# A change to a kernel

A Trainium2 kernel in raw Bass. Each change is traced through the code before it is run; then its result is given, and at the end why.

## The inputs

From the reference program:

~~~python
D_MODEL = 1024
BATCH = 1
SEQ = 512
DEPTH = 1
CHUNK = 64
Q_BLOCK = 128
MEM_LEN = 256
SB_HEADS = 8
SB_HEAD_DIM = 64
SB_W = SB_HEADS * SB_HEAD_DIM
RET_HEADS = 8
RET_QK_DIM = 64
RET_V_DIM = 128
RET_QK_W = RET_HEADS * RET_QK_DIM
RET_V_W = RET_HEADS * RET_V_DIM
ROPE_BASE = 10000.0
IN_SPLITS = (SB_W, SB_W, SB_W, RET_QK_W, RET_QK_W, RET_V_W, RET_V_W, D_MODEL, D_MODEL)
IN_W = sum(IN_SPLITS)
X_HEADS = 4
X_HEAD_DIM = D_MODEL // X_HEADS
N_EXPERTS = 32
TOP_K = 4
D_FF = D_MODEL
SWIGLU_LIMIT = 7.0
SWIGLU_ALPHA = 1.702
EXPERT_BLOCK = 128
NORM_EPS = 1e-5
kernel_name = "hybrid_stickbreak_retention_xattn_moe"
_drawn_inputs = setup_inputs
def setup_inputs(seed: int = 0) -> dict:
    key = jax.random.key(seed)
    ks = jax.random.split(key, 20)
    f32 = jnp.float32
    def w(k, shape, fan_in):
        return jax.random.normal(k, shape, f32) * fan_in ** -0.5
    def gain(k, shape):
        return 1.0 + 0.02 * jax.random.normal(k, shape, f32)
    L = DEPTH
    return {
        "x": jax.random.normal(ks[0], (BATCH, SEQ, D_MODEL), f32),
        "mem": jax.random.normal(ks[1], (BATCH, MEM_LEN, D_MODEL), f32),
        "g_mix": gain(ks[2], (L, D_MODEL)),
        "w_in": w(ks[3], (L, D_MODEL, IN_W), D_MODEL),
        "w_sb_o": w(ks[4], (L, SB_W, D_MODEL), SB_W),
        "w_ret_o": w(ks[5], (L, RET_V_W, D_MODEL), RET_V_W),
        "w_mix_out": w(ks[6], (L, D_MODEL, D_MODEL), D_MODEL),
        "g_xattn": gain(ks[7], (L, D_MODEL)),
        "g_mem": gain(ks[8], (L, D_MODEL)),
        "w_cq": w(ks[9], (L, D_MODEL, D_MODEL), D_MODEL),
        "w_ckv": w(ks[10], (L, D_MODEL, 2 * D_MODEL), D_MODEL),
        "w_co": w(ks[11], (L, D_MODEL, D_MODEL), D_MODEL),
        "g_moe": gain(ks[12], (L, D_MODEL)),
        "w_router": w(ks[13], (L, D_MODEL, N_EXPERTS), D_MODEL),
        "b_router": 0.01 * jax.random.normal(ks[14], (L, N_EXPERTS), f32),
        "w_exp_in": w(ks[15], (L, N_EXPERTS, D_MODEL, 2 * D_FF), D_MODEL),
        "b_exp_in": 0.01 * jax.random.normal(ks[16], (L, N_EXPERTS, 2 * D_FF), f32),
        "w_exp_out": w(ks[17], (L, N_EXPERTS, D_FF, D_MODEL), D_FF),
        "b_exp_out": 0.01 * jax.random.normal(ks[18], (L, N_EXPERTS, D_MODEL), f32),
        "g_final": gain(ks[19], (D_MODEL,)),
    }
def setup_inputs(seed=0):
    import zlib
    import numpy as np
    out = dict(_drawn_inputs(seed))
    spreads = {}
    factors = {'g_xattn': 3.022,
     'g_mem': 4.384,
     'b_exp_in': 37.054,
     'b_exp_out': 42.805,
     'g_final': 8.027,
     'g_moe': 5.034,
     'b_router': 7.202}
    for name, (base, spread) in spreads.items():
        noise = np.random.default_rng([zlib.crc32(name.encode()), seed]).standard_normal(out[name].shape)
        drawn = base * np.exp(spread * noise) if base else spread * noise
        out[name] = __import__('jax').numpy.asarray(drawn.astype(out[name].dtype))
    for name, factor in factors.items():
        out[name] = (out[name] * factor).astype(out[name].dtype)
    return out
~~~

## The kernel

This version passes the check below. Parts that the changes do not touch are left out, as marked.

~~~python
import itertools
from contextlib import ExitStack
import numpy as np
import concourse.bass as bass
from concourse import mybir
ALU = mybir.AluOpType
ACT = mybir.ActivationFunctionType
F32 = mybir.dt.float32
F32R = mybir.dt.float32r
BF16 = mybir.dt.bfloat16
U32 = mybir.dt.uint32
AX = mybir.AxisListType
P = 128
T = 512
TT = T // P
# ... lines 16 to 22 left out
NE = 32
# ... lines 24 to 29 left out
GR = 3
CAP = 32 * GR
SMALL = 15
BIG = NE - SMALL
CYCLE = (3, 2)
# ... lines 35 to 38 left out
OVER = (T * TOPK - 1) // CAP
# ... lines 40 to 51 left out
SILU_MAX = float(np.float32(ALPHA * LIMIT / (1.0 + np.exp(-ALPHA * LIMIT))))
# ... lines 53 to 68 left out
def groups(p):
    return GR if p < 2 else CYCLE[p % 2]
# ... lines 71 to 95 left out
class Joined:
    def __init__(self, first, rest, n):
        self.first, self.rest, self.n = first, rest, n
    def __getitem__(self, at):
        p, k, cut = at
        return (self.first if k < self.n else self.rest)[p, k, cut]
# ... lines 102 to 122 left out
def layer_kernel(nc, x, mem, w_in, w_sb_o, w_ret_o, w_mix_out, w_cq, w_ckv, w_co,
                 g_moe, w_router, b_router, w_exp_in, b_exp_in, w_exp_out, b_exp_out, g_final, gains,
                 c_mats, c_rot, c_dec, c_tok, out):
    slabs, DENSE, outs_total = lay_slabs()
    assert DENSE % RAW == 0
    DP = 2 * DENSE
    with ExitStack() as ctx:
        def sb(name, shape, dt=F32):
            return ctx.enter_context(nc.sbuf_tensor(name, shape, dt))
        def sem(name):
            return ctx.enter_context(nc.semaphore(name))
        dense = ExitStack()
        def early(name, shape, dt=F32):
# ... lines 136 to 142 stand in the diff
        ps = ctx.enter_context(nc.psum_tensor("ps", [P, 8, 512], F32))
        op2 = early("op2", [P, 4096], F32R)
        raw = early("raw", [P, RAW, CH])
        wh = early("wh", [P, SPL, PC], F32R)
        wl = early("wl", [P, SPL, PC], F32R)
        oph = early("oph", [P, KT * T], F32R)
        opl = early("opl", [P, KT * T], F32R)
        acts = early("acts", [P, 3072], F32R)
        bias = early("bias", [P, BC], F32R)
        bsel = early("bsel", [P, P], F32R)
        dense.close()
        ring = sb("ring", [P, EC, CH])
        moe = sb("moe", [P, 5120 + 4 * CH])
        bias_f = moe[:, 8192:8192 + 3 * D]
        bias_b = sb("bias_b", [P, 2 * D + D], BF16)
        sel_c = sb("sel_c", [P, 3, 32], BF16)
# ... lines 159 to 200 left out
        before, ones, iota, exp_rows = (mats2[:, n, :] for n in range(4))
# ... lines 202 to 205 left out
        logit_t = spare[:, 256:768]
        ss_more = xmax
        at = 12928
        names = {}
        for name, n in (("top", 32), ("topi", 32), ("idxf", 16), ("gate", 16), ("gsum", 4), ("grec", 4), ("nmax", 4),
                        ("oh", 512), ("sel", 128), ("slot", 128), ("cnt", 32), ("slots", TT * NC), ("brt", 32), ("tabi", 32),
                        ("nov", 1), ("tokf", 2 * TT), ("key", 32), ("ord", 32), ("shift", 32),
                        ("dense", TT * NE), ("parts", 3 * TT * NE // 2)):
            names[name] = w_(at, n)
            at += n
        assert at <= 15104
        square = (logit_t, names["oh"], names["slots"][:, 0:512])
        w_rt = spare[:, 0:256].rearrange("p (k n) -> p k n", k=KT)
        top = names["top"].rearrange("p (t n) -> p t n", t=TT)
        topi = names["topi"].bitcast(U32).rearrange("p (t n) -> p t n", t=TT)
# ... lines 221 to 235 stand in the diff
        sel = names["sel"].rearrange("p (t e) -> p t e", t=TT)
        slot = names["slot"].rearrange("p (t e) -> p t e", t=TT)
        slots = names["slots"].rearrange("p (t c) -> p t c", t=TT)
        table = names["tabi"][0:1, :].bitcast(U32)
        order = names["ord"][0:1, :].bitcast(U32)
        n_over = names["nov"][0:1, :].bitcast(U32)
        larger = moe[:, 1792:1792 + NE * NE].rearrange("p (e f) -> p e f", e=NE)
        holder = moe[0:1, 2816:2816 + NE * NE].rearrange("p (e f) -> p e f", e=NE)
        place = moe[:, 3840:3840 + NE]
        order_f = moe[0:1, 3904:3904 + NE]
        OB = (BLK - 1) * NE
        ov_ex, ov_pos, ov_c = (names["oh"][0:1, OB * n:OB * n + OB] for n in range(3))
# ... lines 248 to 253 left out
        tok_row, tok_acc = ([buf[0:1, at + CAP * b:at + CAP * b + CAP].bitcast(U32) for b in range(2)]
                            for buf, at in ((moe, 768), (spare, 960)))
        y_cols = spare[:, 0:GR * 256]
        def act_t(g):
            return m_(3328, g * 256).rearrange("p (h j s n) -> p h j s n", h=2, j=g, s=4)
        glu_s = m_(1792, GR * 256).rearrange("p (j a n) -> p j a n", j=GR, a=2)
        act_n = m_(2560, GR * 256).rearrange("p (j a n) -> p j a n", j=GR, a=2)
        y_sb = m_(4096, GR * 256).rearrange("p (j n) -> p j n", j=GR)
        pick = m_(4864, TT * CAP // 2).bitcast(BF16).rearrange("p (t n) -> p t n", t=TT)
        pick_f = m_(4096, TT * CAP).rearrange("p (t n) -> p t n", t=TT)
# ... lines 264 to 315 left out
        bias_turn, at_made, at_kept, y_kept, order_ready = (
            sem(n) for n in ("bias_turn", "at_made", "at_kept", "y_kept", "order_ready"))
        f_last = sem("f_last")
        yt_made, yt_kept, acc_done, acc_pool, acc_step, acc_zero, row_kept = (
            sem(n) for n in ("yt_made", "yt_kept", "acc_done", "acc_pool", "acc_step", "acc_zero", "row_kept"))
        rows_saved, back_done, over_used = (sem(n) for n in ("rows_saved", "back_done", "over_used"))
        found_out, spread_done, now_ready = (sem(n) for n in ("found_out", "spread_done", "now_ready"))
# ... lines 323 to 345 left out
        def expert_chunk(e, c):
            if c < W1:
                return w_exp_in[0, bass.ds(e, 1), c * P:(c + 1) * P, :].rearrange("o p n -> p (o n)")
            q = c - W1
            return w_exp_out[0, bass.ds(e, 1), 2 * P * q:2 * P * q + 2 * P, :].rearrange("o (p a) n -> p (o a n)", a=2)
# ... lines 351 to 390 left out
        def load_some(engine, row, at):
            return nc.values_load_multi_w_load_instructions(
                row[:, bass.ds(at, 8)], engines=[engine], min_val=0, max_val=T - 1,
                skip_runtime_bounds_check_because="the row is clamped to the last token when it is written")[1]
        def pool_copies(n):
            return sum(2 * groups(k) for k in range(1, n + 1))
        def add_columns(engine, add, row, g, lo, hi, wait=None):
            columns = y_cols[:, 0:g * 256].rearrange("p (h j s n) -> p s h j n", h=2, j=g, s=4)
            for s in range(lo, hi, 8):
                for i, token in enumerate(load_tokens(engine, row, s)):
                    if wait is not None and s + i:
                        wait(s + i)
                    at = acc_t[:, :, bass.ds(token, 1)].rearrange("p (s h) n -> p s h n", h=2)
                    j, n = divmod(s + i, 32)
                    ins = add(at, at, columns[:, :, :, j, n:n + 1], ALU.add)
# ... lines 406 to 410 left out
        def _(sp):
# ... lines 412 to 436 left out
            def expert_at(n):
                return sp.value_load(order[0:1, bass.ds(n, 1)], min_val=0, max_val=NE - 1)
# ... lines 439 to 471 left out
            with sp.If(n > 0):
                with sp.Fori(0, OVER) as j:
                    with sp.If(j < n):
                        b = sp.value_load(table[0:1, bass.ds(j, 1)], min_val=0, max_val=OB - 1)
# ... lines 476 to 486 left out
        def _(pool):
            pool.dma_start(ident, c_mats[0]).then_inc(in_mats, 16)
# ... lines 489 to 511 left out
            for r in range(3):
                rows = slice(32 * r, 32 * r + 32)
                pool.dma_start(bias_f[rows, 0:2 * D], b_exp_in[0]).then_inc(in_bias, 16)
                pool.dma_start(bias_f[rows, 2 * D:3 * D], b_exp_out[0]).then_inc(in_bias, 16)
# ... lines 516 to 538 left out
            def expert_at(n):
                return pool.value_load(order[0:1, bass.ds(n, 1)], min_val=0, max_val=NE - 1)
            def bias_of(dst, e):
                nc.gpsimd.tensor_copy(dst, exp_rows[0:96, bass.ds(e, 1)].to_broadcast([96, 32])).then_inc(sel_ready, 1)
            def bias_on(old, e=None):
                bias_of(sel_old, old)
# ... lines 545 to 547 left out
            def copy_part(b, g):
                with pool.Fori(2 * g, 4 * g) as eight:
                    for i, token in enumerate(load_some(mybir.EngineType.Pool, tok_row[b], eight * 8)):
                        ins = nc.gpsimd.tensor_copy(x_t(g, b)[:, :, bass.ds(eight * 8 + i, 1)], h_cols[:, :, bass.ds(token, 1)])
                    ins.then_inc(x_pool, 1)
            def add_rows(n, g, b, first=None):
                pool.wait_ge(row_kept, n + 1)
# ... lines 555 to 557 left out
                pool.sem_inc(bias_turn, 1)
                columns = y_cols[:, 0:g * 256].rearrange("p (h j s n) -> p s h j n", h=2, j=g, s=4)
                first = 32 * g - 32 if first is None else first
                for j in range(first // 32, g):
                    with pool.Fori(max(first - 32 * j, 0) // 8, 4) as eight:
                        for i, token in enumerate(load_some(mybir.EngineType.Pool, tok_acc[b], eight * 8 + 32 * j)):
                            at = acc_t[:, :, bass.ds(token, 1)].rearrange("p (s h) n -> p s h n", h=2)
                            ins = nc.gpsimd.tensor_tensor(at, at, columns[:, :, :, j, bass.ds(eight * 8 + i, 1)], ALU.add)
                        ins.then_inc(acc_pool, 1)
            pool.wait_ge(row_ready, 2)
            copy_part(1, groups(1))
            pool.wait_ge(order_ready, 1)
            def step(p, i, old, e):
                pool.wait_ge(sel_used, p + 1)
                pool.sem_inc(bias_turn, 1)
                bias_on(old, e)
                pool.wait_ge(row_ready, p + 3)
                pool.sem_inc(bias_turn, 1)
# ... lines 576 to 578 left out
            add_rows(0, groups(0), 0)
            step(2, 0, expert_at(2), expert_at(3))
            add_rows(1, groups(1), 1)
# ... lines 582 to 593 left out
            add_rows(NE - 2, CYCLE[0], 0, CAP // 2)
# ... lines 595 to 598 left out
            with pool.If(n > 0):
                with pool.Fori(0, OVER) as j:
                    with pool.If(j < n):
                        b = pool.value_load(table[0:1, bass.ds(j, 1)], min_val=0, max_val=OB - 1)
# ... lines 603 to 606 left out
                        pool.sem_inc(bias_turn, 1)
                        copy_part(0, GR)
        @block.scalar
        def _(act):
# ... lines 611 to 643 left out
            def operand_hi(dst, n0, tiles, cols, gain=None, first_tr=0, first=0, banks=(4, 5, 6, 7)):
                for k in range(first, tiles):
# ... lines 646 to 828 left out
            def copy_part(b, g):
                with act.Fori(0, 2 * g) as eight:
                    for i, token in enumerate(load_some(mybir.EngineType.Activation, tok_row[b], eight * 8)):
                        ins = nc.scalar.activation(x_t(g, b)[:, :, bass.ds(eight * 8 + i, 1)], h_cols[:, :, bass.ds(token, 1)], ACT.Copy)
                    ins.then_inc(x_act, 1)
            def y_cols_keep(n, g, over=False):
# ... lines 835 to 838 left out
                act.sem_inc(bias_turn, 1)
                nc.scalar.activation(y_cols[:, 0:g * 256].rearrange("p (h n) -> p h n", h=2), ps[:, 6:8, 0:g * P], ACT.Copy).then_inc(yt_kept, 1)
            def gate_silu(n, g, first=False):
                act.wait_ge(lin_ready, n + 1)
                if not first:
# ... lines 844 to 850 left out
            def y_evict(n, g, down_end):
                act.wait_ge(now_ready, n + 1)
                act.wait_ge(w_used, down_end)
                for j in range(g):
                    a = j % 2 * 256
                    ins = nc.scalar.activation(y_sb[:, j, :], ps[:, 4 + j // 2, a:a + 256], ACT.Copy, scale=gate_now[:, j:j + 1])
                ins.then_inc(y_kept, 1)
            for k in range(KT):
                act.wait_ge(xt_made, k // 4 + 1)
                nc.scalar.activation(x_t(groups(0), 0)[:, k, :], ps[:, 6 + k // 4, k % 4 * CAP:(k % 4 + 1) * CAP], ACT.Copy,
                                     scale=g_moe_c[:, k:k + 1]).then_inc(xt_kept, 1)
            act.wait_ge(row_ready, 2)
            copy_part(1, groups(1))
            gate_silu(0, groups(0), first=True)
            act_keep(0, groups(0))
            act.wait_ge(row_ready, 3)
            copy_part(0, CYCLE[0])
            gate_silu(1, groups(1))
            y_evict(0, groups(0), DOWNS)
            act_keep(1, groups(1))
            y_cols_keep(0, groups(0))
            act.wait_ge(row_ready, 4)
            copy_part(1, CYCLE[1])
            def step(p, i, before, more=True):
# ... lines 875 to 877 left out
                if more:
                    y_cols_keep(p - 1, before)
                    act.wait_ge(row_ready, p + 3)
                    act.sem_inc(bias_turn, 1)
# ... lines 882 to 892 left out
            step(2, 0, groups(1))
# ... lines 894 to 899 left out
            def last_square(t, more=0):
                rows = o_sb[:, t, :] if more else ps[:, 2 * t:2 * t + 2, :].rearrange("p a n -> p (a n)")
                nc.scalar.activation(m_(0, D), rows, ACT.Square,
# ... lines 903 to 911 left out
            with act.If(n > 0):
                act.preload_act_table_set("silu_and_others")
                with act.Fori(0, OVER) as j:
                    with act.If(j < n):
                        act.wait_ge(row_ready, j + (NE + 1))
                        act.sem_inc(bias_turn, 1)
                        copy_part(0, GR)
                        gate_silu(j + NE, GR)
                        act_keep(j + NE, GR)
                        y_evict(j + (NE - 1), GR, j * EC + (LAST + EC))
                        y_cols_keep(j + (NE - 1), GR, over=True)
# ... lines 923 to 927 left out
        def _(dve):
# ... lines 929 to 955 left out
            def operand_lo(dst, hi, n0, tiles, cols, gain=None, first=0, banks=(4, 5, 6, 7)):
                for k in range(first, tiles):
# ... lines 958 to 1017 left out
            def decayed(h):
# ... lines 1019 to 1021 left out
                for kb in range(4):
# ... lines 1023 to 1027 left out
                    for b in range(2, n // P):
                        ins = nc.vector.scalar_tensor_tensor(
                            scores[:, h % 2, OFFA[kb] + b * P:OFFA[kb] + b * P + P], ps[:, 4 + kb, b * P:b * P + P],
                            float(np.exp(LOG_DECAY[h] * P * (b - 1))), decay[:, h % 2, P:2 * P], ALU.mult, ALU.mult)
# ... lines 1032 to 1060 left out
            def bias_rest(part):
                rows = slice(0, 64 - 32 * part)
                dve.wait_ge(b_hi, part + 1)
                nc.vector.tensor_tensor(bias_f[rows, :], bias_f[rows, :], bias_b[rows, :], ALU.subtract).then_inc(b_lo, 1)
# ... lines 1065 to 1135 left out
                    v = res[:, t, n * 512:(n + 1) * 512]
                    return nc.vector.tensor_tensor(v, ps[:, t, :], v, ALU.add)
                take(f"co{n}", add_res)
            dve.wait_ge(n_sq, 18)
            chain(nc.vector.tensor_tensor(ss, ss, ss_more, ALU.add))
            chain.wait()
            chain(nc.vector.tensor_scalar(rstd, ss, 1.0 / D, EPS, ALU.mult, ALU.add))
            chain.wait()
            nc.vector.reciprocal(rstd, rstd).then_inc(n_inv, 1)
            dve.wait_ge(n_sqrt, 7)
            dve.wait_ge(in_moe, 48)
            for t in range(TT):
# ... lines 1148 to 1156 stand in the diff
                chain(nc.vector.scalar_tensor_tensor(logit[:, t, :], ps[:, 1, t * NE:(t + 1) * NE], rstd[:, t:t + 1],
                                                     names["brt"], ALU.mult, ALU.add))
            chain.wait()
            for t in range(TT):
                chain(nc.vector.max(top[:, t, :], logit[:, t, :]))
            chain.wait()
            nc.vector.tensor_scalar(names["nmax"].rearrange("p (t o) -> p t o", o=1), top[:, :, 0:1], -1.0, None,
                                    ALU.mult).then_inc(route_done, 1)
            for t in range(TT):
                chain(nc.vector.max_index(topi[:, t, :], top[:, t, :], logit[:, t, :]))
            chain.wait()
            chain(nc.vector.tensor_copy(idxf, topi[:, :, 0:TOPK]))
            chain.wait()
            iota_b = iota[:, 0:NE].unsqueeze(1).unsqueeze(1).to_broadcast([P, TT, TOPK, NE])
            chain(nc.vector.tensor_tensor(oh, iota_b, idxf.unsqueeze(3).to_broadcast([P, TT, TOPK, NE]), ALU.is_equal))
# ... lines 1172 to 1183 left out
            def choose(c, g):
                nc.vector.tensor_tensor(pick[:, :, 0:32 * g], iota[:, 0:32 * g].unsqueeze(1).to_broadcast([P, TT, 32 * g]),
                                        slots[:, :, bass.ds(c, 1)].to_broadcast([P, TT, 32 * g]), ALU.is_equal).then_inc(pick_ready, 1)
            def expert_at(n):
                return dve.value_load(order[0:1, bass.ds(n, 1)], min_val=0, max_val=NE - 1)
            nc.vector.tensor_tensor(pick_f, iota[:, 0:CAP].unsqueeze(1).to_broadcast([P, TT, CAP]),
                                    slots[:, :, 0:1].to_broadcast([P, TT, CAP]), ALU.is_equal).then_inc(pick_ready, 1)
# ... lines 1191 to 1195 left out
            chain(nc.vector.scalar_tensor_tensor(unselected, sel, 0.0, unselected, ALU.is_equal, ALU.mult))
# ... lines 1197 to 1206 left out
            chain(nc.vector.tensor_tensor(oh2, oh, gate.unsqueeze(3).to_broadcast([P, TT, TOPK, NE]), ALU.mult))
            chain.wait()
            chain(nc.vector.tensor_reduce(gate_te, oh2.rearrange("p t k e -> p t e k"), AX.X, ALU.add))
            chain.wait()
            chain(nc.vector.tensor_copy(gate_parts[:, 0], gate_te))
            chain.wait()
            chain(nc.vector.tensor_tensor(gate_rest, gate_te, gate_parts[:, 0], ALU.subtract))
            chain.wait()
            chain(nc.vector.tensor_copy(gate_parts[:, 1], gate_rest))
            chain.wait()
            chain(nc.vector.tensor_tensor(gate_rest, gate_rest, gate_parts[:, 1], ALU.subtract))
            chain.wait()
# ... lines 1219 to 1248 stand in the diff
                dve.wait_ge(acc_done, n)
                dve.wait_ge(acc_pool, n * 4)
                dve.sem_inc(bias_turn, 1)
                columns = y_cols[:, 0:g * 256].rearrange("p (h j s n) -> p s h j n", h=2, j=g, s=4)
                last = (32 * g - 32 if last is None else last) - 8
                for j in range(last // 32 + 1):
                    if last > 32 * j:
                        with dve.Fori(0, min(last - 32 * j, 32) // 8) as eight:
                            for i, token in enumerate(load_some(mybir.EngineType.DVE, tok_acc[b], eight * 8 + 32 * j)):
                                at = acc_t[:, :, bass.ds(token, 1)].rearrange("p (s h) n -> p s h n", h=2)
                                nc.vector.tensor_tensor(at, at, columns[:, :, :, j, bass.ds(eight * 8 + i, 1)], ALU.add)
                add_columns(mybir.EngineType.DVE, nc.vector.tensor_tensor, tok_acc[b], g, last, last + 8).then_inc(acc_done, 1)
            key, shift = names["key"], names["shift"]
            chain(nc.vector.scalar_tensor_tensor(key, names["cnt"], float(NE), iota[:, 0:NE], ALU.mult, ALU.subtract))
            chain.wait()
            for e in range(2):
                chain(nc.vector.tensor_scalar(key[:, e:e + 1], key[:, e:e + 1], float((4 - 2 * e) * T * NE), None, ALU.add))
# ... lines 1266 to 1270 left out
            index(0, groups(0), 0, first=True)
            choose_with(1, 1, groups(1))
            chain.wait()
            chain(nc.vector.tensor_tensor(holder, iota[0:1, 0:NE].unsqueeze(2).to_broadcast([1, NE, NE]),
                                          place[0:1, :].unsqueeze(1).to_broadcast([1, NE, NE]), ALU.is_equal))
# ... lines 1276 to 1286 left out
            chain(nc.vector.tensor_scalar(shift, place, float(BIG), float(CAP - LOW), ALU.is_ge, ALU.mult))
# ... lines 1288 to 1290 left out
            for j in range(1, BLK):
                chain(nc.vector.tensor_scalar(slots[:, :, j * NE:(j + 1) * NE], slot, -1.0 - CAP * j, None, ALU.add))
            chain.wait()
            index(1, groups(1), 1)
            third = expert_at(2)
            choose_with(third, third, CYCLE[0])
            def overflow():
# ... lines 1298 to 1300 left out
                for j in range(BLK - 1):
                    chain(nc.vector.tensor_scalar(ov_ex[:, j * NE:(j + 1) * NE], cnt[0:1, :], float(CAP * (j + 1)), None, ALU.is_gt))
# ... lines 1303 to 1305 left out
                chain(nc.vector.tensor_scalar(ov_c[:, P:OB], iota[0:1, 0:OB - P], float(P), None, ALU.add))
# ... lines 1307 to 1310 left out
                for a, b in ((0, 6), (6, 12), (12, 18), (18, OVER)):
                    ov_eq = spare[0:1, 0:(b - a) * OB].rearrange("p (i c) -> p i c", i=b - a)
                    shape = [1, b - a, OB]
                    chain(nc.vector.tensor_tensor(ov_eq, ov_pos.unsqueeze(1).to_broadcast(shape),
                                                  ov_tab[:, a:b].unsqueeze(2).to_broadcast(shape), ALU.is_equal))
# ... lines 1316 to 1323 left out
            def swiglu(n, g, up_end, first=False):
                dve.wait_ge(w_used, up_end)
                if not first:
# ... lines 1327 to 1332 left out
            swiglu(0, groups(0), UP0, first=True)
            keep_row(0, groups(0), 0)
            index(2, CYCLE[0], 0, rows=1)
# ... lines 1336 to 1338 left out
            swiglu(1, groups(1), EC + UPS)
            keep_row(1, groups(1), 1)
            index(3, CYCLE[1], 1, rows=2)
            fifth = expert_at(4)
            choose_with(fifth, fifth, CYCLE[0])
            now(0, groups(0))
            def turn(p, i, done, g):
                add_rows(p - 2, done, i)
                swiglu(p, CYCLE[i], p * EC + UPS)
                keep_row(p, CYCLE[i], i, p - 1)
                index(p + 2, CYCLE[i], i, rows=p + 1)
# ... lines 1350 to 1352 left out
            turn(2, 0, groups(0), groups(1))
            turn(3, 1, groups(1), CYCLE[0])
            with dve.Fori(2, CYCLES - 1) as m:
                for i in range(2):
                    turn(m * 2 + i, i, CYCLE[i], CYCLE[1 - i])
            turn(NE - 4, 0, CYCLE[0], CYCLE[1])
            add_rows(NE - 5, CYCLE[1], 1)
            swiglu(NE - 3, CYCLE[1], (NE - 3) * EC + UPS)
            keep_row(NE - 3, CYCLE[1], 1, NE - 4)
            index(NE - 1, CYCLE[1], 1, rows=NE - 2)
            now(NE - 4, CYCLE[0], NE - 4)
            last = expert_at(NE - 1)
            for h in range(2):
                ins = nc.vector.tensor_tensor(pick_l[:, :, h, :], pick[:, :, 0:LOW], gate_te[:, :, bass.ds(last, 1)].to_broadcast([P, TT, LOW]),
                                              ALU.mult)
# ... lines 1368 to 1377 stand in the diff
            n = dve.value_load(n_over, min_val=0, max_val=OVER)
            def last_rstd(t, more=0):
                dve.wait_ge(n_sq, 19 + t + more)
                chain(nc.vector.tensor_scalar(rstd[:, t:t + 1], ss[:, t:t + 1], 1.0 / D, EPS, ALU.mult, ALU.add))
                chain.wait()
                nc.vector.reciprocal(rstd[:, t:t + 1], rstd[:, t:t + 1]).then_inc(n_inv, 1)
            def last_norm(t, more=0):
                dve.wait_ge(n_sqrt, 8 + t + more)
                rows = o_sb[:, t, :] if more else ps[:, 2 * t:2 * t + 2, :].rearrange("p a n -> p (a n)")
                nc.vector.scalar_tensor_tensor(o_sb[:, t, :], rows, rstd[:, t:t + 1], g_fin_b,
                                               ALU.mult, ALU.mult).then_inc(f_last, 1)
            dve.wait_ge(in_gfin, 16)
# ... lines 1390 to 1394 left out
            with dve.If(n > 0):
# ... lines 1396 to 1400 left out
                with dve.Fori(0, OVER) as j:
                    with dve.If(j < n):
                        b = dve.value_load(table[0:1, bass.ds(j, 1)], min_val=0, max_val=OB - 1)
                        choose_with(b + NE, b % NE, GR)
                        index(j + NE, GR, 0)
                        now(j + (NE - 1), GR, j + NE)
                        swiglu(j + NE, GR, j * EC + (LAST + W1))
# ... lines 1408 to 1410 left out
                        dve.sem_inc(bias_turn, 1)
                        add_columns(mybir.EngineType.DVE, nc.vector.tensor_tensor, tok_row[0], GR, 0, CAP,
                                    lambda s, j=j: dve.wait_ge(acc_step, j * (CAP - 1) + s)).then_inc(acc_done, 1)
# ... lines 1414 to 1422 left out
        def _(pe):
# ... lines 1424 to 1427 left out
            def project(name, oh_, ol_, ready=None, meanwhile={}, free={}):
                s = slabs[name]
                for c in range(2 * s.chunks):
# ... lines 1431 to 1433 left out
                    for t in range(s.tiles):
# ... lines 1435 to 1439 left out
                        for a in range(2):
# ... lines 1441 to 1443 left out
                            first, last = k == 0, k == 4 * s.chunks - 1
                            o = ps[:, t, 0:s.cols]
                            cut = slice(t * P, (t + 1) * P)
                            if s.kind == "T":
                                ins = three(o, w_h[:, a, cut], w_l[:, a, cut], oh_[:, k, :], ol_[:, k, :], first, last)
                            else:
                                ins = three(o, oh_[:, k, cut], ol_[:, k, cut], w_h[:, a, :], w_l[:, a, :], first, last)
# ... lines 1451 to 1456 left out
            def transposes(src, tiles, n0, ks=range(KT)):
                for k in ks:
                    if n0 + k >= 4:
                        pe.wait_ge(op_lo, n0 + k - 3)
                    for t in range(tiles):
                        ins = nc.tensor.transpose(ps[:, 4 + k % 4, t * P:(t + 1) * P], src[:, t, k * P:(k + 1) * P], ident)
                    ins.then_inc(tr_done, 1)
            pe.wait_ge(in_mats, 16)
            for t in range(TT):
                pe.wait_ge(n_xs, t + 1)
                for k in range(KT):
                    ins = nc.tensor.transpose(ps[:, X_BANK[k], t * P:(t + 1) * P], x_nat[:, t, k * P:(k + 1) * P], ident)
# ... lines 1469 to 1502 left out
            def less_soft(u):
                p, kb = UNITS[u]
                pe.wait_ge(soft_lo, u + 1)
                for hh in range(2):
                    for b in range(3, kb - 1, -1):
                        n = T - P * b
                        for part in soft_parts(hh, b):
                            ins = nc.tensor.matmul(ps[:, 2 * (u % RING) + hh, P * (b - kb):P * (b - kb) + n],
                                                   neg_from_r if b == kb else neg_ones_r, part, start=False, stop=True,
                                                   skip_group_check=True)
                ins.then_inc(zc_done, 1)
            def pair_out(u):
# ... lines 1515 to 1521 left out
                for hh in range(2):
                    a = p * P + 64 * hh
                    ins = nc.tensor.matmul(ps[64 * hh:64 * hh + 64, 6, kb * P:T], v_sb[:, kb, a:a + 64], wts[:, u % RING, hh, 0:n],
                                           start=(kb == 3), stop=(kb == 0), tile_position=(0, 64 * hh), skip_group_check=True)
# ... lines 1526 to 1596 left out
            for u in range(XH * TT + 5):
# ... lines 1598 to 1605 left out
                if 2 <= u < XH * TT + 2:
# ... lines 1607 to 1610 left out
                    for m in range(MT):
                        ins = nc.tensor.transpose(ps[:, 4 + v % 2, m * P:(m + 1) * P], prob[:, v % 4, m * P:(m + 1) * P], ident)
# ... lines 1613 to 1616 left out
            def router_transposes(half):
                for t in range(TT):
                    pe.wait_ge(tile_out["dve"], slabs[f"co{half}"].out0 + t + 1)
                    for k in range(4 * half, 4 * half + 4):
                        ins = nc.tensor.transpose(ps[:, ROUTER_BANK[k], t * P:(t + 1) * P], res[:, t, k * P:(k + 1) * P], ident)
                        if t == TT - 1:
                            ins.then_inc(ht_done, 1)
            def router_product(half):
                if half == 0:
                    pe.wait_ge(rt_ready, 1)
                for k in range(4 * half, 4 * half + 4):
                    pe.wait_ge(ht_out, 4 if half == 0 else k + 1)
                    j = NE * (k % 4)
                    ins = nc.tensor.matmul(ps[j:j + NE, 4, :], w_rt[:, k, :], acc_t[:, k, :], start=(k < 4),
                                           stop=(k >= 4), tile_position=(0, j), skip_group_check=True)
# ... lines 1632 to 1642 left out
            def column_turn(k):
                for t in range(TT):
                    ins = nc.tensor.transpose(ps[:, COLUMN_BANK[k], t * P:(t + 1) * P], h_nat[:, t, k * P:(k + 1) * P], ident)
# ... lines 1646 to 1649 left out
            pe.wait_ge(rank_in, 1)
            for t in range(TT):
                for b in range(t + 1):
                    nc.tensor.matmul(ps[:, 2, t * NE:(t + 1) * NE], before_b if b == t else ones_b, sel_b[:, b, :],
                                     start=(b == 0), stop=(b == t))
            for b in range(TT):
                ins = nc.tensor.matmul(ps[:, 1, 0:NE], ones_b, sel_b[:, b, :], start=(b == 0), stop=(b == TT - 1))
            ins.then_inc(rank_done, 1)
            def index(n, g, first=False):
                pe.wait_ge(pick_ready, n + 2)
                if not first:
                    pe.wait_ge(found_out, n)
# ... lines 1662 to 1682 stand in the diff
                pe.wait_ge(y_kept, ys)
                for h in range(2):
                    for j in range(g):
                        ins = nc.tensor.transpose(ps[:, 6 + h, j * P:(j + 1) * P], y_sb[:, j, h * P:(h + 1) * P], ident)
                ins.then_inc(yt_made, 1)
            def back_turn(t, ks=range(KT)):
                for k in ks:
                    ins = nc.tensor.matmul(ps[:, 2 * t + k // 4, k % 4 * P:(k % 4 + 1) * P], acc_t[:, k, t * P:(t + 1) * P], ident,
                                           start=(k % 4 == 0), stop=True, skip_group_check=True)
                return ins
            def act_turn(n, g, columns=None):
                pe.wait_ge(act_ready, n + 1)
# ... lines 1695 to 1699 left out
                for h in range(2):
                    for j in range(g):
                        ins = nc.tensor.transpose(ps[:, 6 + h, j * P:(j + 1) * P], act_n[:, j, h, :], ident)
# ... lines 1703 to 1711 left out
            def up(n, g, sel, first=False, over=None, between={}):
                if not first:
                    pe.wait_ge(x_act, pool_copies(n) if over is None else over * (2 * GR) + (pool_copies(NE - 1) + 2 * GR))
                    pe.wait_ge(x_pool, pool_copies(n) if over is None else over * (2 * GR) + (pool_copies(NE - 1) + 2 * GR))
# ... lines 1716 to 1718 left out
                for j in range(g):
                    for s in range(4):
                        ins = nc.tensor.matmul(ps[32 * s:32 * s + 32, j, :], sel_now, b_in[:, s, :, :], start=True, stop=False,
                                               tile_position=(0, 32 * s), skip_group_check=True)
                if first:
                    ins.then_inc(sel_used, 1)
                xt = x_t(g, 0 if over is not None else n % 2)
                for k in range(KT):
                    if first:
                        pe.wait_ge(xt_kept, k + 1)
                    w = chunk_in(None if over is not None else up_chunk(n, k), over, k).rearrange("p (g s n) -> p s g n", g=2, s=4)
                    for j in range(g):
                        for s in range(4):
                            ins = nc.tensor.matmul(ps[32 * s:32 * s + 32, j, :], xt[:, k, 32 * j:32 * j + 32], w[:, s, :, :],
                                                   start=False, stop=(k == KT - 1), tile_position=(0, 32 * s), skip_group_check=True)
# ... lines 1734 to 1738 left out
            def down(n, g, sel, first=False, over=None):
                pe.wait_ge(at_kept, n + 1)
                if not first:
                    pe.wait_ge(y_kept, n)
                pe.wait_ge(sel_ready, sel)
                for j in range(g):
                    for s in range(4):
                        ins = nc.tensor.matmul(y_bank(s, j), sel_old, b_out[:, s, :], start=(j % 2 == 0), stop=False,
                                               tile_position=(0, 32 * s), skip_group_check=True)
                ins.then_inc(sel_used, 1)
                at = act_t(g)
                for q in range(W2):
                    w = chunk_in(None if over is not None else down_chunk(n, q), over, W1 + q).rearrange("p (a s n) -> p a s n", a=2, s=4)
                    for a in range(2):
                        for j in range(g):
                            for s in range(4):
                                ins = nc.tensor.matmul(y_bank(s, j), at[:, a, j, q, :], w[:, a, s, :], start=False,
                                                       stop=(q == W2 - 1 and a == 1), tile_position=(0, 32 * s),
                                                       skip_group_check=True)
                    ins.then_inc(w_used, 1)
            def last_down(between={}):
# ... lines 1760 to 1763 left out
                for h in range(2):
                    for j in range(2):
                        ins = nc.tensor.matmul(bank(h, j), sel_last, bias_b[0:96, 2 * D + 512 * h:2 * D + 512 * h + 512], start=True,
                                               stop=False, tile_position=(0, 64 * h + 32 * j), skip_group_check=True)
                ins.then_inc(sel_used, 1)
                at = act_t(2)
                for q in range(W2):
                    w = chunk_in(down_chunk(NE - 1, q)).rearrange("p (a h n) -> p a h n", a=2, h=2)
                    for a in range(2):
                        for h in range(2):
                            for j in range(2):
                                ins = nc.tensor.matmul(bank(h, j), at[:, a, j, q, :], w[:, a, h, :], start=False,
                                                       stop=(q == W2 - 1 and a == 1), tile_position=(0, 64 * h + 32 * j),
                                                       skip_group_check=True)
# ... lines 1778 to 1780 left out
            def gates_turn():
# ... lines 1782 to 1784 left out
                for t in range(TT):
                    ins = nc.tensor.transpose(ps[:, 2, t * P:(t + 1) * P], pick_l[:, t, :, :].rearrange("p h n -> p (h n)"), ident)
                ins.then_inc(gl_made, 1)
            def own_rows(t):
                for h in range(2):
                    rows = slice(64 * h, 64 * h + 64)
                    ins = nc.tensor.matmul(ps[:, 2 * t + h, :], gate_l[rows, t * P:(t + 1) * P], y_last[rows, :],
                                           start=False, stop=True, skip_group_check=True)
                return ins
            def tile_back(t):
# ... lines 1795 to 1797 left out
                elif t == 1:
# ... lines 1799 to 1801 left out
                    pe.wait_ge(now_ready, NE - 1)
# ... lines 1803 to 1807 left out
                column_turn(k)
            pe.wait_ge(pick_ready, 1)
            for k in range(KT):
                for t in range(TT):
                    ins = nc.tensor.matmul(ps[:, 6 + k // 4, k % 4 * CAP:(k % 4 + 1) * CAP], h_nat[:, t, k * P:(k + 1) * P], pick_f[:, t, :],
                                           start=(t == 0), stop=(t == TT - 1))
                if k % 4 == 3:
                    ins.then_inc(xt_made, 1)
            pe.wait_ge(b_hi, 3)
            pe.wait_ge(ht_out, 2 * KT)
            pe.wait_ge(tok_ready, 1)
            up(0, groups(0), 1, first=True, between={0: lambda: index(0, groups(0), first=True), 3: lambda: index(1, groups(1))})
# ... lines 1820 to 1832 stand in the diff
                act_turn(p, CYCLE[i], p - 1)
            for p in range(2, NE - 2):
# ... lines 1835 to 1841 stand in the diff
                pe.wait_ge(yt_kept, NE - 2)
                y_turn(NE - 2, CYCLE[0], NE - 1, NE - 1)
            up(NE - 1, CYCLE[1], 2 * NE - 1, between={0: rows_turn})
            tile_back(1)
            act_turn(NE - 1, CYCLE[1], NE - 1)
            tile_back(0)
            last_down({0: lambda: tile_back(2)})
            back_turn(TT - 1, range(KT // 2))
            pe.wait_ge(y_kept, NE)
            for t in range(TT):
                if t == TT - 1:
                    back_turn(t, range(KT // 2, KT))
                own_rows(t).then_inc(own_done, 1)
            pe.wait_ge(route_done, 2)
            n = pe.value_load(n_over, min_val=0, max_val=OVER)
            with pe.If(n > 0):
                pe.wait_ge(rows_saved, TT)
# ... lines 1859 to 1865 stand in the diff
                        y_turn(j + (NE - 1), GR, j + (NE + 1), j + (NE + 1))
                pe.wait_ge(acc_done, n + (NE - 1))
                for t in range(TT):
                    back_turn(t).then_inc(back_done, 1)
V_PIECES = (0, 1, 2, 3, 4, 5, 6)
V_DONE = (0, 2, 4, 6)
R_PIECES = (7, 9, 10, 12, 14, 16, 17, 18)
R_DONE = (9, 12, 16, 18)
SPLIT_AT = {1: (5, 6), 7: (6, 7), 8: (7, 8), 10: (8, 9), 12: (9, 10), 18: (10, 13)}
OFF = {3: 0, 2: 128, 1: 384, 0: 768}
OFFA = {0: 0, 1: 512, 2: 896, 3: 1152}
X_BANK = (4, 5, 0, 1, 2, 3, 6, 7)
# ... lines 1878 to 1903 left out
~~~

## The check

Each version is built for the chip and then run in the instruction-level simulator with its race detector on. The run must end, and the outputs must be finite and agree with the reference within bounds. A version can fail by a data race, a semaphore race, a deadlock, NaN or inf, wrong values, a read of memory that it has not written, or a refusal by the build. The simulator fills memory that was never written with NaN and refuses most reads of bytes that still belong to an earlier tile. The race detector takes semaphore waits and drains, with what follows from them, as order. Queue order serves between TensorE's matmuls and transposes, except in the row-tile case below; on another engine it does not order a compute instruction's write after an earlier compute instruction's read, whatever the distance. It also counts as data races, when nothing orders them, two engines on one PSUM bank and 32-partition quadrant, reads included; two matmuls from different row tiles of one tiling mode into one bank and quadrant; and two Pool instructions in which different Q7 cores both read or both write the same 16 partitions, the cores being counted from each operand's start partition. A wait on an engine's compute instruction covers its earlier compute instructions. Most reads of SBUF or PSUM bytes last written under another tensor's name are refused, padding included.

## Change 1, to the kernel above

~~~diff
--- before.py
+++ after.py
@@ -136,7 +136,7 @@
             return dense.enter_context(nc.sbuf_tensor(name, shape, dt))
         ident = sb("ident", [P, P])[:, :]
         small = sb("small", [P, 100])
-        spare = sb("spare", [P, 12 * CAP + 40])
+        spare = sb("spare", [P, 12 * CAP + 32])
         with nc.sbuf_tensor("wend", [P, 4, PC], F32R) as wend_:
             wend = wend_
         work = sb("work", [P, 15360])
@@ -221,15 +221,16 @@
         idxf = names["idxf"].rearrange("p (t n) -> p t n", t=TT)
         gate = names["gate"].rearrange("p (t n) -> p t n", t=TT)
         at = 12 * CAP
-        for name, n in (("column", 3 * TT), ("found", 2 * 3 * 2), ("gate_now", GR), ("tokv", TT)):
+        for name, n in (("column", 4 * TT), ("parts_of", 1), ("gate_now", GR), ("tokv", TT)):
             names[name] = spare[:, at:at + n]
             at += n
         gate_te = names["dense"].rearrange("p (t e) -> p t e", t=TT)
         gate_parts = names["parts"].bitcast(BF16).rearrange("p (c t e) -> p c t e", c=3, t=TT)
         gate_rest = moe[:, 2304:2304 + TT * NE].rearrange("p (t e) -> p t e", t=TT)
         unselected = moe[:, 2432:2432 + TT * NE].rearrange("p (t e) -> p t e", t=TT)
-        column = names["column"].bitcast(BF16).rearrange("p (t c v) -> p t c v", t=TT, v=2)
-        found = names["found"][0:CAP, :].rearrange("p (b r v) -> p b r v", b=2, v=2)
+        column = names["column"].bitcast(BF16).rearrange("p (t c v) -> p t c v", t=TT, c=2)
+        parts_of = names["parts_of"]
+        found, found_old = (spare[32:35, at:at + 2 * CAP].rearrange("p (b n) -> p b n", b=2) for at in (768, 960))
         gate_now = names["gate_now"]
         oh = names["oh"].rearrange("p (t k e) -> p t k e", t=TT, k=TOPK)
         oh2 = moe[:, 1792:2304].rearrange("p (t k e) -> p t k e", t=TT, k=TOPK)
@@ -1148,9 +1149,9 @@
                 nc.vector.tensor_scalar(h_nat[:, t, :], res[:, t, :], rstd[:, t:t + 1], None, ALU.mult).then_inc(nat_ready, 1)
             tok_f = names["tokf"].rearrange("p (t c) -> p t c", t=TT)
             tok_v = names["tokv"].rearrange("p (t o) -> p t o", o=1)
-            nc.vector.memset(found, 0.0)
-            nc.vector.memset(column[:, :, 2, 0], 0.0)
-            nc.vector.tensor_copy(column[:, :, 0:2, 0], tok_f)
+            nc.vector.memset(column[:, :, 1, 2], 0.0)
+            nc.vector.tensor_scalar(parts_of, ident[:, 32:33], 0.0, None, ALU.is_equal)
+            nc.vector.tensor_copy(column[:, :, :, 0], tok_f)
             chain(nc.vector.scalar_tensor_tensor(tok_v, tok_f[:, :, 0:1], 2.0 * T + 1.0, tok_f[:, :, 1:2], ALU.add, ALU.add))
             dve.wait_ge(lg_done, 1)
             for t in range(TT):
@@ -1219,30 +1220,29 @@
             chain(nc.vector.tensor_copy(gate_parts[:, 2], gate_rest))
             chain.wait()
             def choose_with(c, e, g):
-                nc.vector.tensor_copy(column[:, :, :, 1:2], gate_parts[:, :, :, bass.ds(e, 1)].rearrange("p c t o -> p t c o"))
+                nc.vector.tensor_copy(column[:, :, :, 1:2], gate_parts[:, 0:2, :, bass.ds(e, 1)].rearrange("p c t o -> p t c o"))
+                nc.vector.tensor_copy(column[:, :, 0, 2:3], gate_parts[:, 2, :, bass.ds(e, 1)])
                 choose(c, g)
             choose_with(0, 0, groups(0))
             def index(n, g, b, first=False, rows=None):
                 dve.wait_ge(idx_done, n + 1)
                 if rows is not None:
                     dve.wait_ge(row_kept, rows)
-                nc.vector.tensor_scalar(tok_row[b][:, 0:32 * g], ps[0:1, 3, 64:64 + 32 * g], float(2 * T), float(T - 1),
+                nc.vector.tensor_scalar(tok_row[b][:, 0:32 * g], ps[32:33, 3, 64:64 + 32 * g], float(2 * T), float(T - 1),
                                         ALU.add, ALU.min).then_inc(row_ready, 1)
-                if not first:
-                    dve.wait_ge(found_out, n)
-                    nc.vector.tensor_copy(found[:, b, 0:2, :], found[:, 1 - b, 1:3, :])
-                nc.vector.tensor_copy(found[0:32 * g, b, 2, :], ps[0:32 * g, 3, 0:2]).then_inc(found_out, 1)
+                nc.vector.tensor_copy(found[:, b, 0:32 * g], ps[32:35, 3, 64:64 + 32 * g]).then_inc(found_out, 1)
             def keep_row(n, g, b, added=None):
                 dve.wait_ge(row_ready, n + 1)
                 if added is not None:
                     dve.wait_ge(acc_pool, added * 4)
-                nc.vector.tensor_copy(tok_acc[b][:, 0:32 * g], tok_row[b][:, 0:32 * g]).then_inc(row_kept, 1)
+                nc.vector.tensor_copy(tok_acc[b][:, 0:32 * g], tok_row[b][:, 0:32 * g])
+                dve.wait_ge(found_out, n + 1)
+                nc.vector.tensor_copy(found_old[:, b, 0:32 * g], found[:, b, 0:32 * g]).then_inc(row_kept, 1)
             def now(n, g, used=None):
                 dve.wait_ge(spread_done, n + 1)
                 if used is not None:
                     dve.wait_ge(y_kept, used)
-                spread = ps[:, 3, 8:8 + 2 * g].rearrange("p (j v) -> p j v", v=2)
-                nc.vector.tensor_copy(gate_now[:, 0:g], spread[:, :, 1]).then_inc(now_ready, 1)
+                nc.vector.tensor_copy(gate_now[:, 0:g], ps[:, 3, 8:8 + g]).then_inc(now_ready, 1)
             def add_rows(n, g, b, last=None):
                 dve.wait_ge(row_kept, n + 1)
                 dve.wait_ge(yt_kept, n + 1)
@@ -1368,10 +1368,10 @@
             ins.then_inc(pickl_ready, 1)
             add_rows(NE - 4, CYCLE[0], 0)
             swiglu(NE - 2, CYCLE[0], (NE - 2) * EC + UPS)
+            keep_row(NE - 2, CYCLE[0], 0, NE - 3)
             now(NE - 3, CYCLE[1], NE - 3)
             now(NE - 2, CYCLE[0], NE - 2)
             add_rows(NE - 3, CYCLE[1], 1)
-            keep_row(NE - 2, CYCLE[0], 0, NE - 3)
             add_rows(NE - 2, CYCLE[0], 0, CAP // 2)
             swiglu(NE - 1, CYCLE[1], DP + up_chunk(NE - 1, W1))
             dve.wait_ge(route_done, 2)
@@ -1662,21 +1662,20 @@
                     pe.wait_ge(row_ready, n)
                 for t in range(TT):
                     for c in range(2):
-                        nc.tensor.matmul(ps[0:1, 3, 64:64 + 32 * g], column[:, t, c, 0:1], pick[:, t, 0:32 * g],
-                                         start=(t == 0 and c == 0), stop=(t == TT - 1 and c == 1), skip_group_check=True)
-                for t in range(TT):
-                    for c in range(3):
-                        ins = nc.tensor.matmul(ps[0:32 * g, 3, 0:2], pick[:, t, 0:32 * g], column[:, t, c, :],
-                                               start=(t == 0 and c == 0), stop=(t == TT - 1 and c == 2))
+                        ins = nc.tensor.matmul(ps[32:35, 3, 64:64 + 32 * g], column[:, t, c, 0:3], pick[:, t, 0:32 * g],
+                                               start=(t == 0 and c == 0), stop=(t == TT - 1 and c == 1), tile_position=(0, 32),
+                                               skip_group_check=True)
                 ins.then_inc(idx_done, 1)
-            def spread(n, g, nows, founds, b, r=0):
-                pe.wait_ge(found_out, founds)
+            def spread(n, g, nows, rows, b, fresh=False):
+                pe.wait_ge(found_out if fresh else row_kept, rows)
                 pe.wait_ge(now_ready, nows)
+                if fresh:
+                    pe.sem_inc(bias_turn, 1)
+                gates = (found if fresh else found_old)[:, b, :]
                 for j in range(g):
                     for s in range(4):
-                        ins = nc.tensor.matmul(ps[32 * s:32 * s + 32, 3, 8 + 2 * j:10 + 2 * j], ident[0:32 * g, 32 * j:32 * j + 32],
-                                               found[0:32 * g, b, r, :], start=True, stop=True, tile_position=(0, 32 * s),
-                                               skip_group_check=True)
+                        ins = nc.tensor.matmul(ps[32 * s:32 * s + 32, 3, 8 + j:9 + j], gates[:, 32 * j:32 * j + 32], parts_of[32:35, :],
+                                               start=True, stop=True, tile_position=(32, 32 * s), skip_group_check=True)
                 ins.then_inc(spread_done, 1)
             def y_turn(n, g, ats, ys):
                 pe.wait_ge(at_kept, ats)
@@ -1820,13 +1819,13 @@
             index(2, CYCLE[0])
             act_turn(0, groups(0))
             up(1, groups(1), 3)
-            spread(0, groups(0), 0, 3, 0)
+            spread(0, groups(0), 0, 1, 0)
             index(3, CYCLE[1])
             down(0, groups(0), 2, first=True)
             act_turn(1, groups(1), 0)
             def step(p, i, old, older, b, to_index=True):
                 up(p, CYCLE[i], p * 2 + 1, between={0: lambda: y_turn(p - 2, older, p, p - 1)})
-                spread(p - 1, old, p - 1, p + 2, b)
+                spread(p - 1, old, p - 1, p, b)
                 if to_index:
                     index(p + 2, CYCLE[i])
                 down(p - 1, old, p * 2)
@@ -1835,7 +1834,7 @@
                 step(p, p % 2, groups(p - 1), groups(p - 2), (p + 1) % 2)
             step(NE - 2, 0, groups(NE - 3), groups(NE - 4), (NE - 1) % 2, to_index=False)
             gates_turn()
-            spread(NE - 2, CYCLE[0], NE - 2, NE, 1, 1)
+            spread(NE - 2, CYCLE[0], NE - 2, NE - 1, 0)
             y_turn(NE - 3, CYCLE[1], NE - 1, NE - 2)
             down(NE - 2, CYCLE[0], 2 * NE - 2)
             def rows_turn():
@@ -1859,7 +1858,7 @@
                 with pe.Fori(0, OVER) as j:
                     with pe.If(j < n):
                         index(j + NE, GR)
-                        spread(j + NE, GR, j + (NE - 1), j + (NE + 1), 0, 2)
+                        spread(j + NE, GR, j + (NE - 1), j + (NE + 1), 0, True)
                         up(j + NE, GR, j * 2 + (2 * NE + 1), over=j)
                         act_turn(j + NE, GR, j + (NE - 1))
                         down(j + NE, GR, j * 2 + (2 * NE + 2), over=j)
~~~

### Trace

1. The hunks, in order:
   - `spare` shrinks to `12 * CAP + 32` columns.
   - `column` becomes 16 words, `parts_of` is one word, and `found`/`found_old` move to `spare[32:35, ...]` at columns 768 and 960.
   - The set-up writes `column[:, :, 1, 2]`, `parts_of` and column value 0.
   - On DVE, `choose_with`, `index`, `keep_row` and `now` change. `row_kept` now also covers `found_old`, and `now` reads `ps[:, 3, 8:8+g]`.
   - In the DVE tail, `keep_row(NE-2)` moves ahead of two `now` calls.
   - On PE, `index` makes one group into `ps[32:35, 3, 64:...]`. `spread` contracts three rows at `tile_position=(32, 32 * s)` and waits on `row_kept` instead of `found_out`.
   - The arguments of the `spread` calls change, the overflow call included.

2. Space and shapes. CAP = 96, so `spare` has 1184 columns. From 1152 the names take 16+1+3+4 = 24, ending at 1176. `column` has 32 bf16 per partition, viewed as t=4, c=2, v=4, and only v 0:3 is read. `y_cols` ends at 768. `found` is 768..960 and `found_old` 960..1152, on partitions 32..34. `tok_acc` shares 960..1152 but sits on partition 0, so these do not meet.

3. First writes and values. Value 0 comes from `tok_f`, both c's of value 1 from `gate_parts[:, 0:2]`, (c=0, v=2) from part 2, and (c=1, v=2) from the memset. All precede the `pick_ready` increment of `choose`, which covers DVE's earlier instructions. `ident[:, 32:33]` is 1 only at partition 32, so `parts_of[32:35]` is 0, 1, 1. A gate is then row 33 (parts 0 and 1) plus row 34 (part 2), which is the right sum. `parts_of` is written before the router is finished, and PE reads it after waits on later DVE work.

4. Is `index` legal? Stationary `column[:, t, c, 0:3]` gives M=3 on partitions 32..34, and the tile column 32 matches the output start, as the Trainium skill's TensorE page requires. In `spread`, both operands start at partition 32 with K=3, matching row tile 32. Its output starts at 32s, matching the tile column. All `spread` matmuls share one row tile, and `index` uses the full-height mode. Nothing is refused on this ground.

5. Accumulation bits. `spread` with `start=True` clears bank 3's bits in the written quadrant, quadrant 1 included. Each `index` group is issued whole, with no `spread` between its matmuls, so no partial sum is lost. Only bits are cleared, so the row data survives.

6. Buffer reuse. `keep_row(p)` reads `found[:, b]`, and `index(p+2, ..., rows=p+1)` waits for `row_kept` p+1 before overwriting it. `found_old[:, b]` is overwritten by `keep_row(p)` after `now` has waited for the spread of p-2. In the overflow loop `now` waits for `spread_done` before the next `index`. These close.

7. Tail order. `spread(NE-2, ..., NE-1, 0)` needs `row_kept` 31, from `keep_row(NE-2)`, and `now(NE-2)` needs that spread. Had `keep_row` stayed after `now(NE-2)`, the two would wait on each other, and the move avoids that. The moved call waits for `acc_pool` (NE-3)*4, the Pool adds of experts 0..28. Those depend on `y_turn(NE-4)`, which runs in the `up` of step NE-2, before. No cycle appears.

8. Bank 3 between PE and DVE, middle trip. `spread(p-1)` at step p writes bank 3 in all four quadrants. DVE's `index(p+1)` reads `ps[32:33, 3, ...]` and `ps[32:35, 3, ...]`. The old wait, `found_out >= p+2`, covered that read directly. The new one, `row_kept >= p`, is raised by `keep_row(p-1)`, which precedes `index(p+1)` in `turn(p-1)`. Is the read still ordered? `pe.wait_ge(now_ready, p-1)` is met by `now(p-2)`. The printed places put it after the index: `index(3, ...)` then `now(0, ...)`, and `index(NE-1, ...)` then `now(NE-4, ...)`. The line in `turn` is left out, but the count pattern agrees. For those trips `now_ready` covers the read.

9. First trip: `spread(0, groups(0), 0, 1, 0)`. Here `now_ready >= 0` holds at once, so only `row_kept >= 1` remains. DVE order is `keep_row(0, groups(0), 0)`, which raises `row_kept` to 1, then `index(2, CYCLE[0], 0, rows=1)`. The latter waits for `idx_done` 3 and reads bank 3, quadrant 1 twice. So the wait that releases PE is met before the reads begin. The old call waited for `found_out` 3, which is `index(2)`'s own second read.

10. Does some other PE wait before `spread(0)` cover the reads?
    - PE `index(2)` waits for `pick_ready` 4, `found_out` 2 and `row_ready` 2, all from DVE `index(1)` and the third `choose`.
    - `act_turn(0)` waits for `act_ready` 1, produced from `swiglu(0)`, earlier than `keep_row(0)`.
    - `up(1)` waits for `x_act` and `x_pool` at `pool_copies(1)` = 6, supplied by `copy_part(1, groups(1))` after `row_ready` 2.
    - Selector 3 is Pool's; `step` writes selectors before its `row_ready` p+3 wait. Pool's first steps, lines 576 to 578, are left out.
    - PE lines 1695 to 1699 and 1716 to 1718 are also left out. None of the printed waits reaches `row_ready` 3 or `found_out` 3.
    
    The next PE wait that does is `found_out` 3 in `index(3)`, issued after the spread.

11. Do the accesses overlap in bank and quadrant? The s=1 matmul writes `ps[32:64, 3, 8:11]`, and DVE reads partitions 32..34 of bank 3, columns 64 on. Different columns do not help. The PSUM page states that a TensorE write and a VectorE read in the same bank and 32-partition quadrant collide at any address. Nor does the reverse order hold: `index(2)` on DVE waits for `idx_done` 3 and `row_kept` 1, neither of which follows `spread(0)`.

12. PE `index(p+2)` against `now(p-1)`, which reads all of bank 3. DVE `index(p+2)` waits for `idx_done` p+3 before `now(p-1)` in the same turn, so that pair is ordered. The final spread follows `now(NE-3)`, when all main-loop index reads are past. The overflow spread with `fresh=True` waits for `found_out` j+NE+1, covering its own index.

13. Weighing. Layout, values, tiling and tail order hold. The one fault met is at `spread(0)`: the direct wait on `found_out` 3 was dropped, and `row_kept` 1 comes one DVE step too early, with `now_ready` 0 giving no cover. It is an unordered PSUM access on bank 3, quadrant 1, and the forecast is a data race. What could save it is a wait in the unprinted PE or Pool lines.

Verdict before the run: it fails with a data race (chance of passing: 17 in 100).

### Result

The version failed with a data race.

~~~text
PsumBankConflict: PSUM bank conflict (core 0): PE WRITE(ps) and the earlier DVE READ(ps) both use PSUM bank 3, partitions 32-63, and nothing orders them: the earlier instruction is DVE instruction #641 and engine PE is only synchronized with DVE instructions through #639.
Prior Instruction I-6962 : DVE TensorCopy out=[dt.float32@spare_set+38656:[[1184, 3], [1, 96]]] in=[dt.float32@ps_set+132672:[[4096, 3], [1, 96]]]  update:S[found_out]++1
Current Instruction I-15215 :  PE Matmult out=[dt.float32@ps_set+132616:[[4096, 32], [1, 1]]] in=[dt.float32@spare_set+39056:[[1184, 3], [1, 1]], dt.float32@spare_set+38848:[[1184, 3], [1, 32]]] start_tensor_calc=True stop_tensor_calc=True tile_size=(32, 32) tile_position=(32, 32) 
~~~

## Trying a fix

Steps 9 to 11 found it: PE's column 8 write reads `found_old` buffer 0, so it is `spread(0)`; DVE #641 is `index(2)`'s 96-column copy into `found`. PE reached only #639, matching `row_kept`. The dropped `found_out` 3 must return there; later spreads have `now_ready`.

~~~diff
--- before.py
+++ after.py
@@ -1820,4 +1820,5 @@
             act_turn(0, groups(0))
             up(1, groups(1), 3)
+            pe.wait_ge(found_out, 3)
             spread(0, groups(0), 0, 1, 0)
             index(3, CYCLE[1])
~~~

`found_out` 3 is raised by the second bank read of DVE `index(2)`, so both reads precede the spread. PE issues its own `index(2)` earlier, which supplies `idx_done` 3, so no cycle forms; the fourth increment needs PE's later `index(3)`. For later trips `now_ready` already covers the reads. The remaining risk is a fault this one hid, in left-out uses of `spare` or in the moved tail. Chance of passing: 82 in 100.

The patched version passed the check.

The pass confirms that `found_out` 3 restores the missing order: the fault is cured and the change kept; the patched version was not run on a chip. The wait gives up only an overlap of `spread(0)` with `index(2)`'s reads. "so it is `spread(0)`" is too strong: other even-numbered spreads read `found_old` slot 0 as well. "later spreads have `now_ready`" rests, for the middle trips, on the left-out end of `turn`, and the overflow spread has its own `found_out` wait.

## Why change 1 failed

The deciding rule is from the PSUM page of the Trainium skill: two engines at once in one bank and 32-partition quadrant collide, whatever the columns. Before the change `spread(0)` waited for `found_out` 3, which guarded its data and, with it, these bank reads. A chip is exposed too: overlapping accesses raise `PSUM_COLLISION` and can spoil the read. Whether they overlap there was not run.

The trace in hindsight. Steps 9 and 11 decided it, and both hold.

Step 12 is false in "reads all of bank 3": `now` reads `ps[:, 3, 8:8 + g]`, `g` columns in all four quadrants; its ordering argument does not depend on this. Step 10 is false in naming `found_out` 3 as the next covering wait: `index(3)` on PE waits first for `pick_ready` 5. By the count of increments and the pattern of the printed calls, the `choose` that raises it, in left-out lines, follows DVE `index(2)`. Both waits come after `spread(0)`, so the finding stands. Step 1 says that `spread` waits on `row_kept` instead of `found_out`, which is false for the overflow call: with `fresh=True` it still waits on `found_out`, as step 12 has it.

Steps 6, 8 and 12 rested partly on the left-out end of `turn`, and step 10 on left-out PE, Pool and DVE lines, such as what raises `act_ready`. The failing run and the pass of the patched version, which adds one wait before `spread(0)`, settle step 10's doubt: no hidden wait covered the read. The trace named no second fault, and the patched version showed none.

To carry over. When a change moves a consumer's wait to another semaphore, list every access the old wait ordered, reads of the same PSUM bank and quadrant included, and test the first call, where a companion wait may be for 0.
